# A change to a kernel

A Trainium2 kernel in raw Bass for eight cores. Each change is traced through the code before it is run; then its result is given, and at the end why.

## The reference

~~~python
import math
import jax, jax.numpy as jnp
from jax import lax
import numpy as np
D_MODEL = 1024
BATCH = 16
SEQ = 2048
DEPTH = 1
MIX_WIDTH = D_MODEL
ATTN_WIDTH = D_MODEL // 2
SGU_WIDTH = MIX_WIDTH - ATTN_WIDTH
HEAD_DIM = 64
N_HEADS = ATTN_WIDTH // HEAD_DIM
N_KV = 2
GQ = N_HEADS // N_KV
KV_WIDTH = N_KV * HEAD_DIM
WINDOW = 128
BLK = 128
SGU_GROUPS = 8
SGU_GROUP_DIM = SGU_WIDTH // SGU_GROUPS
CHUNK = 128
D_FF = ((8 * D_MODEL // 3) + 127) // 128 * 128
CONV_WIDTH = 3
PLE_DIM = 256
IN_WIDTH = ATTN_WIDTH + 2 * KV_WIDTH + 2 * SGU_WIDTH
RMS_EPS = 1e-6
LN_EPS = 1e-5
NEG_INF = -1e30
kernel_name = "hymba_style_swa_sgu_convffn_ple_encoder"
def rmsnorm(x, g):
    xf = x.astype(jnp.float32)
    y = xf * lax.rsqrt(jnp.mean(xf * xf, axis=-1, keepdims=True) + RMS_EPS)
    return (y * g.astype(jnp.float32)).astype(x.dtype)
def layernorm(x, g, b):
    xf = x.astype(jnp.float32)
    mu = jnp.mean(xf, axis=-1, keepdims=True)
    var = jnp.mean(jnp.square(xf - mu), axis=-1, keepdims=True)
    y = (xf - mu) * lax.rsqrt(var + LN_EPS)
    return (y * g.astype(jnp.float32) + b.astype(jnp.float32)).astype(x.dtype)
def alibi_slopes(n_heads):
    return jnp.exp2(-8.0 * jnp.arange(1, n_heads + 1, dtype=jnp.float32) / n_heads)
def band_blocks(t, nb):
    b = t.shape[0]
    tp = jnp.pad(t, ((0, 0), (BLK, BLK), (0, 0), (0, 0)))
    tp = tp.reshape(b, nb + 2, BLK, t.shape[2], t.shape[3])
    return jnp.concatenate([tp[:, :-2], tp[:, 1:-1], tp[:, 2:]], axis=2)
def windowed_gqa(q, k, v, sink):
    b, s = q.shape[0], q.shape[1]
    nb = s // BLK
    qb = q.reshape(b, nb, BLK, N_KV, GQ, HEAD_DIM)
    kb = band_blocks(k, nb)
    vb = band_blocks(v, nb)
    scores = jnp.einsum('bnqkgd,bnskd->bnkgqs', qb, kb).astype(jnp.float32)
    scores = scores * (HEAD_DIM ** -0.5)
    qi = jnp.arange(BLK)[:, None]
    kj = jnp.arange(3 * BLK)[None, :]
    dist = jnp.abs(qi + BLK - kj)
    key_pos = jnp.arange(nb)[:, None] * BLK - BLK + jnp.arange(3 * BLK)[None, :]
    valid = (dist <= WINDOW)[None] & ((key_pos >= 0) & (key_pos < s))[:, None, :]
    slopes = alibi_slopes(N_HEADS).reshape(N_KV, GQ)
    bias = -slopes[:, :, None, None] * dist.astype(jnp.float32)
    scores = jnp.where(valid[None, :, None, None], scores + bias[None, None], NEG_INF)
    sink_l = sink.astype(jnp.float32).reshape(N_KV, GQ)[None, None, :, :, None, None]
    m = jnp.maximum(jnp.max(scores, axis=-1, keepdims=True), sink_l)
    e = jnp.exp(scores - m)
    denom = jnp.sum(e, axis=-1, keepdims=True) + jnp.exp(sink_l - m)
    probs = (e / denom).astype(v.dtype)
    o = jnp.einsum('bnkgqs,bnskd->bnqkgd', probs, vb)
    return o.reshape(b, s, N_HEADS * HEAD_DIM)
def chunked_sgu(zu, zv, ln_g, ln_b, w_s, b_s):
    b, s = zu.shape[0], zu.shape[1]
    nc = s // CHUNK
    u = jax.nn.gelu(zu, approximate=True)
    vv = layernorm(jax.nn.gelu(zv, approximate=True), ln_g, ln_b)
    vv = vv.reshape(b, nc, CHUNK, SGU_GROUPS, SGU_GROUP_DIM)
    mixed = jnp.einsum('hts,bnshc->bnthc', w_s, vv) + b_s.T[None, None, :, :, None]
    return u * mixed.reshape(b, s, SGU_WIDTH)
def dwconv3_centred(h, w, bias):
    hp = jnp.pad(h, ((0, 0), (1, 1), (0, 0)))
    return hp[:, :-2] * w[0] + hp[:, 1:-1] * w[1] + hp[:, 2:] * w[2] + bias
def setup_inputs(seed: int = 0) -> dict:
    key = jax.random.key(seed)
    ks = jax.random.split(key, 24)
    f32 = jnp.float32
    nrm = lambda k, shape, scale: jax.random.normal(k, shape, f32) * scale
    gain = lambda k, shape: 1.0 + 0.02 * jax.random.normal(k, shape, f32)
    return {
        "x": jax.random.normal(ks[0], (BATCH, SEQ, D_MODEL), f32),
        "p": jax.random.normal(ks[1], (DEPTH, BATCH, SEQ, PLE_DIM), f32),
        "g_mix": gain(ks[2], (DEPTH, D_MODEL)),
        "w_in": nrm(ks[3], (DEPTH, D_MODEL, IN_WIDTH), D_MODEL ** -0.5),
        "attn_sink": nrm(ks[4], (DEPTH, N_HEADS), 0.5),
        "sgu_ln_g": gain(ks[5], (DEPTH, SGU_WIDTH)),
        "sgu_ln_b": nrm(ks[6], (DEPTH, SGU_WIDTH), 0.02),
        "sgu_w": nrm(ks[7], (DEPTH, SGU_GROUPS, CHUNK, CHUNK), CHUNK ** -0.5),
        "sgu_b": 1.0 + nrm(ks[8], (DEPTH, SGU_GROUPS, CHUNK), 0.02),
        "g_attn_out": gain(ks[9], (DEPTH, ATTN_WIDTH)),
        "g_sgu_out": gain(ks[10], (DEPTH, SGU_WIDTH)),
        "w_out": nrm(ks[11], (DEPTH, MIX_WIDTH, D_MODEL), MIX_WIDTH ** -0.5),
        "g_ffn": gain(ks[12], (DEPTH, D_MODEL)),
        "w_up": nrm(ks[13], (DEPTH, D_MODEL, 2 * D_FF), D_MODEL ** -0.5),
        "conv_w": nrm(ks[14], (DEPTH, CONV_WIDTH, D_FF), CONV_WIDTH ** -0.5),
        "conv_b": nrm(ks[15], (DEPTH, D_FF), 0.02),
        "w_down": nrm(ks[16], (DEPTH, D_FF, D_MODEL), D_FF ** -0.5),
        "g_ple": gain(ks[17], (DEPTH, D_MODEL)),
        "w_ple_gate": nrm(ks[18], (DEPTH, D_MODEL, D_MODEL), D_MODEL ** -0.5),
        "w_ple_proj": nrm(ks[19], (DEPTH, PLE_DIM, D_MODEL), PLE_DIM ** -0.5),
        "g_final": gain(ks[20], (D_MODEL,)),
    }
def reference(x, p, g_mix, w_in, attn_sink, sgu_ln_g, sgu_ln_b, sgu_w, sgu_b,
              g_attn_out, g_sgu_out, w_out, g_ffn, w_up, conv_w, conv_b, w_down,
              g_ple, w_ple_gate, w_ple_proj, g_final):
    b, s, _ = x.shape
    h = x
    splits = [ATTN_WIDTH, ATTN_WIDTH + KV_WIDTH, ATTN_WIDTH + 2 * KV_WIDTH,
              ATTN_WIDTH + 2 * KV_WIDTH + SGU_WIDTH]
    for i in range(DEPTH):
        a = rmsnorm(h, g_mix[i])
        z = a @ w_in[i]
        q, k, v, zu, zv = jnp.split(z, splits, axis=-1)
        q = q.reshape(b, s, N_HEADS, HEAD_DIM)
        k = k.reshape(b, s, N_KV, HEAD_DIM)
        v = v.reshape(b, s, N_KV, HEAD_DIM)
        attn_o = windowed_gqa(q, k, v, attn_sink[i])
        sgu_o = chunked_sgu(zu, zv, sgu_ln_g[i], sgu_ln_b[i], sgu_w[i], sgu_b[i])
        merged = jnp.concatenate([rmsnorm(attn_o, g_attn_out[i]),
                                  rmsnorm(sgu_o, g_sgu_out[i])], axis=-1)
        h = h + merged @ w_out[i]
        c = rmsnorm(h, g_ffn[i])
        gate, val = jnp.split(c @ w_up[i], 2, axis=-1)
        gate = dwconv3_centred(gate, conv_w[i], conv_b[i])
        h = h + (jax.nn.gelu(gate, approximate=True) * val) @ w_down[i]
        pg = jax.nn.sigmoid(rmsnorm(h, g_ple[i]) @ w_ple_gate[i])
        h = h + (p[i] @ w_ple_proj[i]) * pg
    return rmsnorm(h, g_final)
~~~

## The kernel

This version passes the check below. Parts that the changes do not touch are left out, as marked.

~~~python
import numpy as np
import concourse.bass as bass
import concourse.mybir as mybir
from concourse.bass_utils import run_bass_kernel_spmd
dt = mybir.dt
AF = mybir.ActivationFunctionType
ALU = mybir.AluOpType
F32, BF16 = dt.float32, dt.bfloat16
ESZ = {dt.float32: 4, dt.bfloat16: 2, dt.uint8: 1, dt.int32: 4, dt.uint32: 4,
       dt.float16: 2, dt.uint16: 2, dt.int16: 2}
GRAN = 64
SCRATCH = 4096
SB_BYTES = 219 * 1024
NLANE = 8
class Op:
    __slots__ = ("src", "idx", "issuer", "emit", "waits", "signals", "clock", "inc", "what")
class Sched:
# ... lines 18 to 38 left out
        self.psum = nc.alloc_psum_tensor("ps", [128, 8, 512], dt.float32)
        self.ps_rr = 0
        self.n_waits = 0
    def sb_view(self, off, shape, dtype):
        n = int(np.prod(shape))
        nb = n * ESZ[dtype]
        assert off % ESZ[dtype] == 0 and off + nb <= SB_BYTES, (off, nb)
        v = self.big[:, off:off + nb].bitcast(dtype)
        if len(shape) == 2:
            v = v.rearrange("p (a b) -> p a b", a=shape[0])
        elif len(shape) == 3:
            v = v.rearrange("p (a b c) -> p a b c", a=shape[0], b=shape[1])
        return v
    def ps_pair(self):
        b = 2 * (self.ps_rr % 4)
        self.ps_rr += 1
        return b
    def ps_bank(self, b, dtype=dt.float32):
# ... lines 57 to 76 left out
    def _record(self, src, issuer, emit, reads, writes, inc, deps=(), what=None):
        op = Op()
        op.src, op.issuer, op.emit, op.inc = src, issuer, emit, inc
# ... lines 80 to 84 left out
        wg = [self._granules(ap) for ap in writes]
        wg = wg + [g for g in rg if g[0]]
        rg = [g for g in rg if not g[0]]
        for (ps, a, b) in rg:
            np.maximum(need, self.sbW[a:b].max(axis=0), out=need)
        for (ps, a, b) in wg:
# ... lines 91 to 103 left out
        for s in np.nonzero(need > know)[0]:
# ... lines 105 to 107 left out
            waits.append((sname, int(need[s])))
# ... lines 109 to 114 left out
        for (ps, a, b) in rg:
            self.sbR[a:b, si] = op.idx
        for (ps, a, b) in wg:
# ... lines 118 to 126 left out
    def dma(self, q, out, in_, after=(), deps=(), **kw):
        lane = self.lanes[q][self.lane_rr[q] % NLANE]
        self.lane_rr[q] += 1
        reads = ([in_] if "DRam" not in type(in_.tensor).__name__ else []) + list(after)
        writes = [out] if "DRam" not in type(out.tensor).__name__ else []
        op = self._record(lane, q, lambda e: e.dma_start(out=out, in_=in_, **kw), reads, writes, 16, deps=deps, what=("dma", (out, in_), {}))
        op.signals = True
        return op
    def emit_all(self, final_wait_ops=()):
# ... lines 136 to 147 left out
        with ExitStack() as st:
            sems = {s: st.enter_context(nc.semaphore(f"s_{s}")) for s in used}
            block = st.enter_context(nc.Block())
            def run(ename):
                def body(e):
                    for o in self.stream[ename]:
# ... lines 154 to 156 left out
                        if o.signals:
                            ins.then_inc(sems[o.src], o.inc)
                    if ename == "sp":
                        for o in final_wait_ops:
                            e.wait_ge(sems[o.src], cnt[o.src][o.idx])
# ... lines 162 to 167 left out
class Ring:
    def __init__(self, views):
        self.v = views
        self.i = 0
    def next(self):
        r = self.v[self.i % len(self.v)]
        self.i += 1
        return r
D = 1024
SEQ = 2048
NSEQ = 2
NTOK = NSEQ * SEQ
NBLK = NTOK // 128
NPAIR = NBLK // 2
SB = SEQ // 128
DFF = 2816
NFC = 22
PW = 256
UPG = [(0, 4), (4, 4), (8, 4), (12, 4), (16, 3), (19, 3)]
RMS_EPS = 1e-6
LN_EPS = 1e-5
CK, CV, CZ = 512, 640, 768
WIN_COLS = 1792
def build_nc():
    nc = bass.Bass("TRN2", target_bir_lowering=False, dynamic_dma_scratch_size=SCRATCH)
# ... lines 193 to 206 stand in the diff
    ind_d = din("ind16", [16, 512])
    wsT_d = din("wsT", [128, 8 * 128])
    dtab_d = din("dtab", [128, 3 * 128])
    ident_d = din("ident", [128, 128])
    sink_d = din("sink", [8])
    lng_d = din("lng", [512])
    lnb_d = din("lnb", [512])
# ... lines 214 to 220 stand in the diff
        return S.op(eng, lambda e: getattr(e, fname)(*args, **kw), reads=r, writes=w, what=(fname, args, kw))
    def alloc(shape, dtype, align=64):
        n = int(np.prod(shape)) * ESZ[dtype]
        off = (top[0] + align - 1) // align * align
        top[0] = off + n
        assert top[0] <= SB_BYTES, f"SBUF overflow {top[0]}"
        return S.sb_view(off, shape, dtype)
    W_OFF = 0
    U_OFF = 45056
    Y_OFF = U_OFF + 19 * 4096
    G_OFF = U_OFF + 22 * 4096
    C_OFF = G_OFF + 20480
    wina = S.sb_view(W_OFF, [8, CZ], BF16)
    winb = S.sb_view(W_OFF + 8 * CZ * 2, [8, 1024], BF16)
    wout = S.sb_view(W_OFF + 8 * WIN_COLS * 2, [8, D], BF16)
    dn = S.sb_view(W_OFF, [NFC, D], BF16)
    upgs, upvs = [], []
    for (c0, G) in UPG:
        o = U_OFF + c0 * 4096
        upgs.append(S.sb_view(o, [8, G * 128], BF16))
        upvs.append(S.sb_view(o + 8 * G * 128 * 2, [8, G * 128], BF16))
    wg = S.sb_view(G_OFF, [8, D], BF16)
    wp = S.sb_view(G_OFF + 16384, [2, D], BF16)
    top[0] = C_OFF
    ident = alloc([128], BF16)
    gvec = alloc([32], F32)
    convp = alloc([NFC, 4], F32)
    nhalf = alloc([16], F32)
# ... lines 249 to 289 stand in the diff
        I("pool", "tensor_tensor", dst, t, nhalf[:, 0:k], ALU.pow, r=[t, nhalf], w=[dst])
    def ps(b, k=1):
        return S.psum[:, b:b + k, :].rearrange("p a b -> p (a b)")
    def scale_rows(wv, gcol):
# ... lines 294 to 335 stand in the diff
        pend.append((count[0] + k, fn))
    def flush(limit):
        while True:
            due = [p for p in pend if p[0] <= limit]
            if not due:
                return
            for p in due:
                pend.remove(p)
                p[1]()
    def job(fn, *a):
        flush(count[0])
# ... lines 347 to 369 stand in the diff
    for va in va_r:
        I("dve", "memset", va[:, :, :, 64:65], 1.0, w=[va])
    I("act", "activation", expsink[:, :], sinkb[:, :], AF.Exp, r=[sinkb], w=[expsink])
    for j in range(3):
# ... lines 374 to 400 stand in the diff
        b = S.ps_pair()
        pk, pv = ps(b), ps(b + 1)
        xT = xT_r[i % 2]
# ... lines 404 to 410 stand in the diff
            ts = slice(bb * 128, (bb + 1) * 128)
# ... lines 412 to 418 stand in the diff
              rs[:, bb:bb + 1], None, ALU.mult, r=[pv, rs], w=[va[:, bb, :, :]])
    qslot = {}
    def Q(i, half):
        if half == 0:
            qslot[i] = S.ps_pair()
        b = qslot[i]
        pq = ps(b + half)
        xT = xT_r[i % 2]
        for cc in range(2):
            c = 2 * half + cc
            for k in range(8):
                I("pe", "matmul", pq[:, cc * PW:(cc + 1) * PW], wina[:, k, c * 128:(c + 1) * 128], xT[:, k, :], start=(k == 0), stop=(k == 7),
                  r=[wina[:, k, c * 128:(c + 1) * 128], xT[:, k, :]], w=[pq])
# ... lines 432 to 465 stand in the diff
            g, c = h // 4, h % 4
# ... lines 467 to 474 stand in the diff
        den, rden = st[:, 0:8], st[:, 8:16]
        den4 = den.rearrange("p (g h) -> p g h", g=2)
# ... lines 477 to 487 stand in the diff
        st = stat_ring.next()
        def sq():
            I("act", "activation", dst[:, :], src[:, :], AF.Square, accum_out=st[:, 0:1], r=[src], w=[st[:, 0:1], dst])
            pool_rstd(st[:, 1:2], st[:, 0:1], 512, RMS_EPS)
            I("pool", "tensor_scalar", dst[:, :], src[:, :], st[:, 1:2], 1.0, ALU.mult, ALU.mult, r=[src, st[:, 1:2]], w=[dst])
        later(2, sq)
    gv_of, nn_of = {}, {}
    def UVZ(n):
        i, bb = n // 2, n % 2
        b = S.ps_pair()
        xT, ts = xblk(i, bb)
        for half in range(2):
            c0 = half * 512
            for k in range(8):
                I("pe", "matmul", ps(b + half), xT[:, k, ts], winb[:, k, c0:c0 + 512], start=(k == 0), stop=(k == 7),
                  r=[xT[:, k, ts], winb[:, k, c0:c0 + 512]], w=[ps(b + half)])
        gvu = gvu_r.next()
        gv_of[n] = gvu
        rs = rsx_r[i % 4][:, bb:bb + 1]
        I("act", "activation", gvu[:, :], ps(b, 2), AF.Gelu_apprx_tanh, scale=rs, r=[ps(b, 2), rs], w=[gvu])
        st = stat_ring.next()
# ... lines 509 to 515 stand in the diff
            I("dve", "bn_stats", bst, gv, r=[gv], w=[bst])
            I("dve", "bn_aggr", mv, bst, r=[bst], w=[mv])
            pool_rstd(rln, mv[:, 1:2], 1, LN_EPS)
            I("dve", "scalar_tensor_tensor", t2[:, :], gv, mv[:, 0:1], lng_bc[:, :], ALU.subtract, ALU.mult,
              r=[gv, mv, lng_bc], w=[t2])
        def bfn():
            I("dve", "scalar_tensor_tensor", nn[:, :], t2[:, :], rln, lnb_bc[:, :], ALU.mult, ALU.add,
              r=[t2, rln, lnb_bc], w=[nn])
        later(1, a)
        later(2 if bb == 0 else 4, bfn)
    def MIX(n):
        i, bb = n // 2, n % 2
        psb = ps(S.ps_pair())
        nn = nn_of.pop(n)
        for hh in range(8):
            cs = slice(hh * 64, (hh + 1) * 64)
            I("pe", "matmul", psb[:, cs], wsT[:, hh, :], nn[:, cs], start=(hh == 0), stop=False, skip_group_check=True,
              r=[wsT[:, hh, :], nn[:, cs]], w=[psb])
# ... lines 534 to 540 stand in the diff
    def transp(src, dst, b, c0):
        pb = ps(b).bitcast(BF16)
        for c in range(len(src)):
            s = src[c]
            I("pe", "transpose", pb[:, (c0 + c) * 128:(c0 + c + 1) * 128], s, ident[:, :], r=[s, ident], w=[ps(b)])
        return pb
    def T(n):
        b = S.ps_pair()
        aos, sgs = aos_of.pop(n), sgs_r[n % 2]
        src = [aos[:, c * 128:(c + 1) * 128] for c in range(4)] + [sgs[:, c * 128:(c + 1) * 128] for c in range(4)]
        pb = transp(src, None, b, 0)
        mT = mT_r.next()
        mT_of[n] = mT
        I("dve", "tensor_copy", mT[:, :, :], pb.rearrange("p (c t) -> p c t", c=8), r=[ps(b)], w=[mT])
    st_of = {}
    def OUT(n):
        b = S.ps_pair()
        mT = mT_of.pop(n)
        for half in range(2):
            hs = slice(half * 512, (half + 1) * 512)
# ... lines 561 to 582 stand in the diff
    def norm_to(src, dst, dstw):
        st = stat_ring.next()
        I("act", "activation", dst[:, :], src[:, :], AF.Square, accum_out=st[:, 0:1], r=[src], w=[st[:, 0:1], dst])
        pool_rstd(st[:, 1:2], st[:, 0:1], D, RMS_EPS)
        I("pool", "tensor_scalar", dst[:, :], src[:, :], st[:, 1:2], 1.0, ALU.mult, ALU.mult, r=[src, st[:, 1:2]], w=[dst])
# ... lines 588 to 594 stand in the diff
        w, bb = b // 2, b % 2
        cb = cb_of.pop(b)
        p = S.ps_pair()
        pb = transp([cb[:, c * 128:(c + 1) * 128] for c in range(8)], None, p, 0)
        cT = cT_r[w % 2]
        o = 1 + bb * 128
        I("act", "activation", cT[:, :, o:o + 128], pb.rearrange("p (c t) -> p c t", c=8), AF.Copy, r=[ps(p)], w=[cT[:, :, o:o + 128]])
        oth = cT_r[(w + 1) % 2]
        if bb == 0:
            if w % WPS == 0:
                I("dve", "memset", cT[:, :, 0:1], 0.0, w=[cT[:, :, 0:1]])
            else:
                I("dve", "tensor_copy", cT[:, :, 0:1], oth[:, :, PW:PW + 1], r=[oth[:, :, PW:PW + 1]], w=[cT[:, :, 0:1]])
                I("dve", "tensor_copy", oth[:, :, PW + 1:PW + 2], cT[:, :, 1:2], r=[cT[:, :, 1:2]], w=[oth[:, :, PW + 1:PW + 2]])
        elif w % WPS == WPS - 1:
            I("dve", "memset", cT[:, :, PW + 1:PW + 2], 0.0, w=[cT[:, :, PW + 1:PW + 2]])
    tail_u = [None]
    def U(w, ci):
        gi = max(g for g in range(6) if UPG[g][0] <= ci)
# ... lines 614 to 643 left out
    def load_hR(b):
        assert len(live) < 4
        live.append(b)
        hR = hR_r.next()
        hR_of[b] = hR
        S.dma("sp", hR[:, :], h_d[b * 128:(b + 1) * 128, :], deps=[st_of[b]])
    def DN(b, half):
        bb = b % 2
        if half == 0:
            dslot[b] = S.ps_pair()
        p = dslot[b]
        hs = slice(half * 512, (half + 1) * 512)
        for ci in range(NFC):
            u = uT[:, ci, bb * 128:(bb + 1) * 128]
            I("pe", "matmul", ps(p + half), u, dn[:, ci, hs], start=(ci == 0), stop=(ci == NFC - 1),
              r=[u, dn[:, ci, hs]], w=[ps(p + half)])
        if half == 1:
            hR = hR_of[b]
# ... lines 662 to 669 stand in the diff
        norm_to(hR_of[b], db, None)
    def TD(b):
        db = db_of.pop(b)
        p = S.ps_pair()
        pb = transp([db[:, c * 128:(c + 1) * 128] for c in range(8)], None, p, 0)
        dT = dT_r.next()
        dT_of[b] = dT
        I("dve", "tensor_copy", dT[:, :, :], pb.rearrange("p (c t) -> p c t", c=8), r=[ps(p)], w=[dT])
    out_stores = []
    def P3(b):
        w, bb = b // 2, b % 2
        dT = dT_of.pop(b)
        pT = pT_r[w % 2]
# ... lines 683 to 696 left out
        I("act", "activation", sg[:, :], ps(p, 2), AF.Tanh, scale=0.5, r=[ps(p, 2)], w=[sg])
        I("dve", "scalar_tensor_tensor", sg[:, :], sg[:, :], 1.0, ps(q, 2), ALU.add, ALU.mult, r=[sg, ps(q, 2)], w=[sg])
        I("dve", "scalar_tensor_tensor", hR[:, :], sg[:, :], 0.5, hR[:, :], ALU.mult, ALU.add, r=[sg, hR], w=[hR])
        st = stat_ring.next()
        def sq():
            jk = sg[:, 0:D // 2].bitcast(BF16)
            I("act", "activation", jk, hR[:, :], AF.Square, accum_out=st[:, 0:1], r=[hR], w=[st[:, 0:1], jk])
            pool_rstd(st[:, 1:2], st[:, 0:1], D, RMS_EPS)
        def fin():
            I("dve", "scalar_tensor_tensor", hR[:, :], hR[:, :], st[:, 1:2], gfin_bc[:, :], ALU.mult, ALU.mult,
              r=[hR, st[:, 1:2], gfin_bc], w=[hR])
            out_stores.append(S.dma("sp", out_d[b * 128:(b + 1) * 128, :], hR[:, :]))
# ... lines 709 to 826 stand in the diff
_NC_CACHE = {}
def _host_layout(inp):
    f = np.float32
    w_in = np.asarray(inp["w_in"][0], f)
# ... lines 831 to 837 stand in the diff
    gvec = np.ascontiguousarray(np.concatenate([pk(inp["g_mix"][0]), pk(inp["g_ffn"][0]), pk(inp["g_ple"][0]), pk(g_mrg)], axis=1))
    cw = np.concatenate([np.asarray(inp["conv_w"][0], f), np.asarray(inp["conv_b"][0], f)[None]], axis=0)
    convp = np.ascontiguousarray(cw.reshape(4, NFC, 128).transpose(2, 1, 0).reshape(128, NFC * 4))
    bs8 = np.ascontiguousarray(np.asarray(inp["sgu_b"][0], f))
    ind16 = np.ascontiguousarray(np.tile(np.kron(np.eye(8, dtype=f), np.ones((1, 64), f)), (2, 1)))
    wsT = np.ascontiguousarray(np.asarray(inp["sgu_w"][0], f).transpose(2, 0, 1).reshape(128, 8 * 128))
    s_ = np.arange(128)[:, None, None]
    j_ = np.arange(3)[None, :, None]
    q_ = np.arange(128)[None, None, :]
# ... lines 847 to 858 stand in the diff
        "lng": np.ascontiguousarray(inp["sgu_ln_g"][0], dtype=f),
        "lnb": np.ascontiguousarray(inp["sgu_ln_b"][0], dtype=f),
        "gfin": np.ascontiguousarray(inp["g_final"], dtype=f),
    }
def kernel(**inputs):
    x = np.asarray(inputs["x"], np.float32)
    p = np.asarray(inputs["p"], np.float32)[0]
    common = _host_layout(inputs)
    if "nc" not in _NC_CACHE:
        _NC_CACHE["nc"] = build_nc()
    nc = _NC_CACHE["nc"]
    in_maps = []
    for c in range(8):
# ... lines 872 to 879 stand in the diff
~~~

## The check

Each version is built for the chip and then run in the instruction-level simulator with its race detector on. The run must end, and the outputs must be finite and agree with the reference within bounds. A version can fail by a data race, a semaphore race, a deadlock, NaN or inf, wrong values, a read of memory that it has not written, or a refusal by the build. The simulator fills memory that was never written with NaN and refuses most reads of bytes that still belong to an earlier tile.

## Change 1, to the kernel above

~~~diff
--- before.py
+++ after.py
@@ -193,14 +193,15 @@
     def din(name, shape):
         return nc.dram_tensor(name, list(shape), F32, kind="ExternalInput").ap()
     x_d = din("x", [NTOK, D])
-    xT_d = din("xT", [NSEQ, D, SEQ])
-    pT_d = din("pT", [NSEQ, 256, SEQ])
-    win_d = din("w_in_r", [D, WIN_COLS])
-    wout_d = din("w_out", [D, D])
-    wup_d = din("w_up", [D, 2 * DFF])
-    wdn_d = din("w_down", [DFF, D])
-    wpg_d = din("w_pg", [D, D])
-    wpp_d = din("w_pp", [256, D])
+    xT_d = din("xT", [NPAIR, 128, 8 * PW])
+    pT_d = din("pT", [NPAIR, 128, 2 * PW])
+    wina_d = din("w_in_a", [128, 8 * CZ])
+    winb_d = din("w_in_b", [128, 8 * 1024])
+    wout_d = din("w_out", [128, 8 * D])
+    wup_d = din("w_up", [128, 16 * DFF])
+    wdn_d = din("w_down", [128, NFC * D])
+    wpg_d = din("w_pg", [128, 8 * D])
+    wpp_d = din("w_pp", [128, 2 * D])
     gvec_d = din("gvec", [128, 32])
     convp_d = din("convp", [128, NFC * 4])
     bs8_d = din("bs8", [8, 128])
@@ -214,7 +215,6 @@
     gfin_d = din("gfin", [D])
     out_d = nc.dram_tensor("out", [NTOK, D], F32, kind="ExternalOutput").ap()
     h_d = nc.dram_tensor("hmid", [NTOK, D], F32, kind="Internal").ap()
-    rs_d = nc.dram_tensor("rsx", [NTOK, 1], F32, kind="Internal").ap()
     S = Sched(nc)
     top = [0]
     def I(eng, fname, *args, r=(), w=(), **kw):
@@ -249,41 +249,44 @@
     stat_ring = Ring([alloc([16], F32) for _ in range(24)])
     X_OFF = top[0]
     g_mix, g_ffn, g_ple, g_mrg = gvec[:, 0:8], gvec[:, 8:16], gvec[:, 16:24], gvec[:, 24:32]
-    xs_r = Ring([alloc([D], F32) for _ in range(2)])
+    x_r = [alloc([D], F32) for _ in range(8)]
     xT_r = [alloc([8, PW], BF16) for _ in range(2)]
-    rsb_r = [alloc([PW], F32) for _ in range(3)]
+    top[0] += 128
+    qT_r = [alloc([4, PW], BF16)]
+    junk = alloc([D], BF16)
+    R_OFF = top[0]
+    rsb_r = [alloc([PW], F32) for _ in range(2)]
+    expb = alloc([3, D], BF16)
+    qT_r.append(alloc([4, PW], BF16))
+    kz_r = [alloc([2, PW], BF16) for _ in range(2)]
+    va_r = [alloc([2, 2, 65], BF16) for _ in range(2)]
+    aos_r = [alloc([512], BF16) for _ in range(2)]
+    sgs_r = [alloc([512], BF16)]
+    mT_r = Ring([alloc([8, 128], BF16) for _ in range(2)])
     rsx_r = [alloc([4], F32) for _ in range(4)]
-    junk = alloc([D], BF16)
-    expb = alloc([3, D], BF16)
-    expsink = alloc([8], F32)
-    sinkb = alloc([8], F32)
-    qT_r = [alloc([4, PW], BF16) for _ in range(2)]
-    kz_r = [alloc([2, PW], BF16) for _ in range(3)]
-    va_r = [alloc([2, 2, 65], BF16) for _ in range(3)]
-    ao_r = Ring([alloc([512], F32) for _ in range(2)])
-    aos_r = Ring([alloc([512], BF16) for _ in range(2)])
-    sgs_r = [alloc([512], BF16) for _ in range(2)]
-    mT_r = Ring([alloc([8, 128], BF16) for _ in range(2)])
-    xr_r = Ring([alloc([D], F32) for _ in range(2)])
-    E_OFF = top[0]
-    E_r = Ring([alloc([3, D], BF16) for _ in range(1)])
     X_END = top[0]
     top[0] = Y_OFF
     gvu_r = Ring([alloc([D], F32) for _ in range(2)])
-    t2_r = Ring([alloc([512], F32) for _ in range(1)])
+    t2 = alloc([512], F32)
     nn_r = Ring([alloc([512], BF16) for _ in range(2)])
-    sgo_r = Ring([alloc([512], F32) for _ in range(2)])
+    sgo = alloc([512], F32)
+    ao = sgo
     wsT = alloc([8, 128], BF16)
     lng_bc = alloc([512], F32)
     lnb_bc = alloc([512], F32)
     bs2x = alloc([128], BF16)
     ind16 = alloc([512], BF16)
-    E_r.v.append(alloc([3, D], BF16))
-    assert top[0] <= C_OFF, top[0]
-    dtab = S.sb_view(E_OFF, [3, 128], F32)
-    bsf = S.sb_view(E_OFF + 1536, [128], F32)
-    bsd = S.sb_view(E_OFF + 2048, [128], F32)
-    bslo = S.sb_view(E_OFF + 2560, [128], BF16)
+    ones = alloc([128], BF16)
+    E_r = Ring([alloc([D], BF16) for _ in range(4)])
+    dg = alloc([4, 128], BF16)
+    rsh_r = [alloc([2], BF16) for _ in range(2)]
+    rsl_r = [alloc([2], F32) for _ in range(2)]
+    expsink = alloc([8], F32)
+    sinkb = alloc([8], F32)
+    sgs_r.append(alloc([512], BF16))
+    assert top[0] <= C_OFF, top[0] - C_OFF
+    dtab = E_r.v[0].bitcast(F32)[:, 0:384].rearrange("p (j q) -> p j q", j=3)
+    bsf, bsd, bslo = E_r.v[1].bitcast(F32)[:, 0:128], E_r.v[1].bitcast(F32)[:, 128:256], E_r.v[2][:, 0:128]
     def pool_rstd(dst, ss, n, eps, k=1):
         t = stat_ring.next()[:, 0:k]
         I("pool", "tensor_scalar", t, ss, 1.0 / n, eps, ALU.mult, ALU.add, r=[ss], w=[t])
@@ -294,42 +297,33 @@
         I("dve", "tensor_scalar", wv, wv, gcol, None, ALU.mult, r=[wv, gcol], w=[wv])
     def wdma(dst, src):
         S.dma("pool", dst, src)
-    def kp(src):
-        return src.rearrange("(k p) n -> p k n", p=128)
-    def load_xs(b):
-        xs = xs_r.next()
-        S.dma("sp", xs[:, :], x_d[b * 128:(b + 1) * 128, :])
-        return xs
+    def wk(dst, src, k0, k1, n):
+        wdma(dst[:, k0:k1, :], src[:, k0 * n:k1 * n].rearrange("p (k n) -> p k n", n=n))
+    def load_x(n):
+        S.dma("sp", x_r[n % 8][:, :], x_d[n * 128:(n + 1) * 128, :])
     def load_xT(i):
-        s, t0 = (2 * i) // SB, ((2 * i) % SB) * 128
-        wdma(xT_r[i % 2][:, :, :], kp(xT_d[s, :, t0:t0 + PW]))
-    xss_of = {}
+        wdma(xT_r[i % 2][:, :, :], xT_d[i].rearrange("p (k t) -> p k t", k=8))
     def stats_x(i):
-        xss_of[i] = [load_xs(2 * i + bb) for bb in range(2)]
-    def stats_y(i):
-        xss = xss_of.pop(i)
-        rsx = rsx_r[i % 4]
+        rsx, rsh, rsl = rsx_r[i % 4], rsh_r[i % 2], rsl_r[i % 2]
         st = stat_ring.next()
         for bb in range(2):
-            xs = xss[bb]
+            xs = x_r[(2 * i + bb) % 8]
             ss = st[:, bb:bb + 1]
             I("act", "activation", junk[:, :], xs[:, :], AF.Square, accum_out=ss, r=[xs], w=[ss, junk])
         pool_rstd(rsx[:, 0:2], st[:, 0:2], D, RMS_EPS, 2)
+        I("pool", "tensor_copy", rsh[:, :], rsx[:, 0:2], r=[rsx], w=[rsh])
+        I("pool", "tensor_tensor", rsl[:, :], rsx[:, 0:2], rsh[:, :], ALU.subtract, r=[rsx, rsh], w=[rsl])
         I("pool", "tensor_scalar", rsx[:, 2:4], rsx[:, 0:2], 0.125, 1.0, ALU.mult, ALU.mult, r=[rsx[:, 0:2]], w=[rsx[:, 2:4]])
-        later(3, lambda: stats_z(i))
-    def stats_z(i):
-        rsx = rsx_r[i % 4]
-        ops = []
         for bb in range(2):
-            b = 2 * i + bb
-            ops.append(S.dma("sp", rs_d[b * 128:(b + 1) * 128, :], rsx[:, bb:bb + 1]))
-        src = rs_d[2 * i * 128:2 * i * 128 + PW, :].rearrange("t o -> (t o)").partition_broadcast(128)
-        S.dma("sp", rsb_r[i % 3][:, :], src, deps=ops)
-    xr_of = {}
-    def load_xr(n):
-        xr = xr_r.next()
-        xr_of[n] = xr
-        S.dma("sp", xr[:, :], x_d[n * 128:(n + 1) * 128, :])
+            I("pool", "tensor_scalar", dg[:, bb, :], ident[:, :], rsx[:, bb:bb + 1], 1.0, ALU.mult, ALU.mult, r=[ident, rsx], w=[dg[:, bb, :]])
+            I("pool", "tensor_scalar", dg[:, 2 + bb, :], ident[:, :], rsl[:, bb:bb + 1], 1.0, ALU.mult, ALU.mult, r=[ident, rsl], w=[dg[:, 2 + bb, :]])
+    def RB(i):
+        b = S.ps_pair()
+        for hl in range(2):
+            I("pe", "matmul", ps(b)[:, 0:PW], ones[:, :], dg[:, 2 * hl:2 * hl + 2, :].rearrange("p a b -> p (a b)"),
+              start=(hl == 0), stop=(hl == 1), r=[ones, dg[:, 2 * hl:2 * hl + 2, :]], w=[ps(b)])
+        rsb = rsb_r[i % 2]
+        I("dve", "tensor_copy", rsb[:, :], ps(b)[:, 0:PW], r=[ps(b)], w=[rsb])
     pend = []
     count = [0]
     def later(k, fn):
@@ -347,23 +341,23 @@
         fn(*a)
         count[0] += 1
     I("pool", "memset", nhalf[:, :], -0.5, w=[nhalf])
+    I("pool", "memset", ones[:, :], 1.0, w=[ones])
+    for n in range(2):
+        load_x(n)
+    S.dma("sp", gvec[:, :], gvec_d)
+    wdma(ident[:, :], ident_d)
     load_xT(0)
-    for kk in range(0, 8, 4):
-        wdma(wina[:, kk:kk + 4, :], kp(win_d[kk * 128:(kk + 4) * 128, 0:CZ]))
-    for kk in range(0, 8, 4):
-        wdma(winb[:, kk:kk + 4, :], kp(win_d[kk * 128:(kk + 4) * 128, CZ:WIN_COLS]))
-    S.dma("sp", gvec[:, :], gvec_d)
-    stats_x(0)
+    for k in range(0, 8, 4):
+        wk(wina, wina_d, k, k + 4, CZ)
     S.dma("sp", sinkb[:, :], sink_d.partition_broadcast(128))
-    S.dma("sp", dtab[:, :, :], dtab_d.rearrange("p (j q) -> p j q", j=3))
+    S.dma("sp", dtab, dtab_d.rearrange("p (j q) -> p j q", j=3))
     S.dma("sp", bsf[0:8, :], bs8_d)
     S.dma("sp", bsf[8:16, :], bs8_d)
+    for n in range(2, 4):
+        load_x(n)
     S.dma("sp", lng_bc[:, :], lng_d.partition_broadcast(128))
     S.dma("sp", lnb_bc[:, :], lnb_d.partition_broadcast(128))
-    stats_y(0)
-    pend.pop()
-    stats_z(0)
-    stats_x(1)
+    S.dma("sp", convp[:, :, :], convp_d.rearrange("p (c f) -> p c f", f=4))
     for kz in kz_r:
         I("dve", "memset", kz[64:128, 0, :], 0.0, w=[kz[:, 0, :]])
         I("dve", "memset", kz[0:64, 1, :], 0.0, w=[kz[:, 1, :]])
@@ -374,27 +368,28 @@
         for h in range(8):
             dst = expb[:, j, h * 128:(h + 1) * 128]
             I("act", "activation", dst, dtab[:, j, :], AF.Exp, scale=-(2.0 ** (-(h + 1))), r=[dtab[:, j, :]], w=[dst])
+    stats_x(0)
+    for k in range(0, 8, 4):
+        wk(winb, winb_d, k, k + 4, 1024)
+    load_xT(1)
+    wdma(wsT[:, :, :], wsT_d.rearrange("p (h t) -> p h t", h=8))
+    wdma(ind16[0:16, :], ind_d)
+    wk(wout, wout_d, 0, 4, D)
+    wk(wout, wout_d, 4, 8, D)
+    for k in range(8):
+        scale_rows(wina[:, k, :], g_mix[:, k:k + 1])
     I("dve", "tensor_copy", bs2x[0:16, :], bsf[0:16, :], r=[bsf], w=[bs2x])
     I("dve", "tensor_tensor", bsd[0:16, :], bsf[0:16, :], bs2x[0:16, :], ALU.subtract, r=[bsf, bs2x], w=[bsd])
     I("dve", "tensor_copy", bslo[0:16, :], bsd[0:16, :], r=[bsd], w=[bslo])
     S.dma("sp", bs2x[8:16, :], bslo[8:16, :])
-    for k in range(8):
-        scale_rows(wina[:, k, :], g_mix[:, k:k + 1])
-    load_xT(1)
-    wdma(wsT[:, :, :], wsT_d.rearrange("p (h t) -> p h t", h=8))
-    wdma(ind16[0:16, :], ind_d)
-    wdma(ident[:, :], ident_d)
-    for kk in range(0, 8, 4):
-        wdma(wout[:, kk:kk + 4, :], kp(wout_d[kk * 128:(kk + 4) * 128, :]))
-    S.dma("sp", convp[:, :, :], convp_d.rearrange("p (c f) -> p c f", f=4))
     def up_load(gi, part):
         c0, G = UPG[gi]
         dst = (upgs, upvs)[part][gi]
-        o = part * DFF + c0 * 128
-        wdma(dst[:, :, :], kp(wup_d[:, o:o + G * 128]))
+        o = c0 * 2048 + part * G * 1024
+        wdma(dst[:, :, :], wup_d[:, o:o + G * 1024].rearrange("p (k n) -> p k n", k=8))
     def up_scale(gi, part, k):
         dst = (upgs, upvs)[part][gi]
-        scale_rows(dst[:, k, :], g_ffn[:, k:k + 1])
+        I("pool", "tensor_scalar", dst[:, k, :], dst[:, k, :], g_ffn[:, k:k + 1], 1.0, ALU.mult, ALU.mult, r=[dst[:, k, :], g_ffn], w=[dst[:, k, :]])
     def xblk(i, bb):
         return xT_r[i % 2], slice(bb * 128, (bb + 1) * 128)
     def KV(i):
@@ -404,7 +399,7 @@
         for k in range(8):
             I("pe", "matmul", pk[:, 0:PW], wina[:, k, CK:CK + 128], xT[:, k, :], start=(k == 0), stop=(k == 7),
               r=[wina[:, k, CK:CK + 128], xT[:, k, :]], w=[pk])
-        kz = kz_r[i % 3]
+        kz = kz_r[i % 2]
         I("act", "activation", kz[0:64, 0, :], pk[0:64, 0:PW], AF.Copy, r=[pk], w=[kz[:, 0, :]])
         I("act", "activation", kz[64:128, 1, :], pk[64:128, 0:PW], AF.Copy, r=[pk], w=[kz[:, 1, :]])
         for bb in range(2):
@@ -412,7 +407,7 @@
             for k in range(8):
                 I("pe", "matmul", pv[:, ts], xT[:, k, ts], wina[:, k, CV:CV + 128], start=(k == 0), stop=(k == 7),
                   r=[wina[:, k, CV:CV + 128], xT[:, k, ts]], w=[pv])
-        va = va_r[i % 3]
+        va = va_r[i % 2]
         rs = rsx_r[i % 4]
         for bb in range(2):
             I("dve", "tensor_scalar", va[:, bb, :, 0:64], pv[:, bb * 128:(bb + 1) * 128].rearrange("p (g d) -> p g d", g=2),
@@ -432,34 +427,32 @@
         if half == 1:
             pqq = ps(b, 2).rearrange("p (c t) -> p c t", c=4)
             qT = qT_r[i % 2]
-            rsb = rsb_r[i % 3]
+            rsb = rsb_r[i % 2]
             I("dve", "tensor_tensor", qT[:, :, :], pqq, rsb[:, :].unsqueeze(1).to_broadcast([128, 4, PW]), ALU.mult,
               r=[ps(b, 2), rsb], w=[qT])
     Ebuf = {}
     def js_of(n):
         return [j for j in range(3) if n // SB == (n - 1 + j) // SB]
     def SC(n, j):
-        if n not in Ebuf:
-            Ebuf[n] = E_r.next()
         if j not in js_of(n):
             return
-        E = Ebuf[n]
+        E = E_r.next()
+        Ebuf[n, j] = E
         kb = n - 1 + j
         b = S.ps_pair()
         qT = qT_r[(n // 2) % 2]
-        kz = kz_r[(kb // 2) % 3]
+        kz = kz_r[(kb // 2) % 2]
         qs = slice((n % 2) * 128, (n % 2) * 128 + 128)
         ks = slice((kb % 2) * 128, (kb % 2) * 128 + 128)
         for g in range(2):
             I("pe", "matmul", ps(b + g), kz[:, g, ks], qT[:, :, qs], start=True, stop=True,
               r=[kz[:, g, ks], qT[:, :, qs]], w=[ps(b + g)])
         rs8 = rsx_r[(kb // 2) % 4][:, 2 + kb % 2:3 + kb % 2]
-        I("act", "activation", E[:, j, :], ps(b, 2), AF.Exp, scale=rs8, r=[ps(b, 2), rs8], w=[E[:, j, :]])
-        later(1, lambda: I("dve", "tensor_tensor", E[:, j, :], E[:, j, :], expb[:, j, :], ALU.mult,
-                           r=[E[:, j, :], expb[:, j, :]], w=[E[:, j, :]]))
+        I("act", "activation", E[:, :], ps(b, 2), AF.Exp, scale=rs8, r=[ps(b, 2), rs8], w=[E])
+        later(1, lambda: I("dve", "tensor_tensor", E[:, :], E[:, :], expb[:, j, :], ALU.mult,
+                           r=[E, expb[:, j, :]], w=[E]))
     aos_of = {}
     def PV(n):
-        E = Ebuf.pop(n)
         b = S.ps_pair()
         js = js_of(n)
         for h in range(8):
@@ -467,8 +460,8 @@
             o = ps(b + g)[:, c * 65:(c + 1) * 65]
             for j in js:
                 kb = n - 1 + j
-                va = va_r[(kb // 2) % 3][:, kb % 2, g, :]
-                e = E[:, j, h * 128:(h + 1) * 128]
+                va = va_r[(kb // 2) % 2][:, kb % 2, g, :]
+                e = Ebuf[n, j][:, h * 128:(h + 1) * 128]
                 I("pe", "matmul", o, e, va, start=(j == js[0]), stop=(j == js[-1]), r=[e, va], w=[o])
         pd = S.psum[:, b:b + 2, 0:260].rearrange("p g (h d) -> p g h d", d=65)
         st = stat_ring.next()
@@ -477,11 +470,10 @@
         I("dve", "tensor_tensor", den4, pd[:, :, :, 64], expsink[:, :].rearrange("p (g h) -> p g h", g=2), ALU.add,
           r=[ps(b, 2), expsink], w=[den])
         I("dve", "reciprocal", rden, den, r=[den], w=[rden])
-        ao = ao_r.next()
         I("dve", "tensor_tensor", ao[:, :].rearrange("p (g h d) -> p g h d", g=2, h=4), pd[:, :, :, 0:64],
           rden.rearrange("p (g h) -> p g h", g=2).unsqueeze(3).to_broadcast([128, 2, 4, 64]), ALU.mult,
           r=[ps(b, 2), rden], w=[ao])
-        aos = aos_r.next()
+        aos = aos_r[n % 2]
         aos_of[n] = aos
         rms_scale(ao, aos)
     def rms_scale(src, dst):
@@ -509,7 +501,6 @@
         st2 = stat_ring.next()
         bst, mv, rln = st[:, 0:6], st[:, 8:10], st2[:, 0:1]
         gv = gvu[:, 0:512]
-        t2 = t2_r.next()
         nn = nn_r.next()
         nn_of[n] = nn
         def a():
@@ -534,7 +525,6 @@
         I("pe", "matmul", psb[:, :], bs2x[0:16, :], ind16[0:16, :], start=False, stop=True, skip_group_check=True,
           r=[bs2x, ind16], w=[psb])
         gvu = gv_of.pop(n)
-        sgo = sgo_r.next()
         I("dve", "tensor_tensor", sgo[:, :], psb, gvu[:, 512:1024], ALU.mult, r=[psb, gvu], w=[sgo])
         rms_scale(sgo, sgs_r[n % 2])
     mT_of = {}
@@ -561,22 +551,31 @@
             for k in range(8):
                 I("pe", "matmul", ps(b + half), mT[:, k, :], wout[:, k, hs], start=(k == 0), stop=(k == 7),
                   r=[mT[:, k, :], wout[:, k, hs]], w=[ps(b + half)])
-        xr = xr_of.pop(n)
+        xr = x_r[n % 8]
         I("dve", "tensor_tensor", xr[:, :], ps(b, 2), xr[:, :], ALU.add, r=[ps(b, 2), xr], w=[xr])
-        st_of[n] = S.dma("sp", h_d[n * 128:(n + 1) * 128, :], xr[:, :])
+        def store():
+            st_of[n] = S.dma("sp", h_d[n * 128:(n + 1) * 128, :], xr[:, :])
+        later(2, store)
+        if n + 8 < NBLK:
+            later(6, lambda: load_x(n + 8))
     top[0] = X_OFF
     hA_r = Ring([alloc([D], F32) for _ in range(2)])
+    cb_r = Ring([alloc([D], BF16) for _ in range(2)])
+    cb_x = [S.sb_view(top[0] + 2048 * j, [D], BF16) for j in range(2)]
+    uT = alloc([NFC, PW], BF16)
+    pT_r = [alloc([2, PW], BF16)]
+    top[0] = X_OFF + 6 * 4096
+    gfin_bc = alloc([D], F32)
+    sg = alloc([D], F32)
     cT_r = [alloc([8, PW + 2], BF16) for _ in range(2)]
-    cb_r = Ring([alloc([D], BF16) for _ in range(2)])
-    gfin_bc = alloc([D], F32)
+    top[0] = X_OFF + 8 * 4096 + 2 * 4096 + 128
     t1_r = Ring([alloc([PW], F32) for _ in range(2)])
     ge_r = Ring([alloc([PW], BF16) for _ in range(2)])
-    uT = alloc([NFC, PW], BF16)
+    pT_r.append(alloc([2, PW], BF16))
+    top[0] = R_OFF
+    hR_r = Ring([alloc([D], F32) for _ in range(4)])
     db_r = Ring([alloc([D], BF16) for _ in range(1)])
     dT_r = Ring([alloc([8, 128], BF16) for _ in range(1)])
-    pT_r = [alloc([2, PW], BF16) for _ in range(2)]
-    sg = alloc([D], F32)
-    hR_r = Ring([alloc([D], F32) for _ in range(4)])
     NW = NTOK // PW
     WPS = SEQ // PW
     cb_of = {}
@@ -588,7 +587,7 @@
     def prepA(b):
         hA = hA_r.next()
         S.dma("sp", hA[:, :], h_d[b * 128:(b + 1) * 128, :], deps=[st_of[b]])
-        cb = cb_r.next()
+        cb = cb_r.next() if b not in (2, 3) else cb_x[b - 2]
         cb_of[b] = cb
         later(2, lambda: norm_to(hA, cb, None))
     def prepT(b):
@@ -662,8 +661,7 @@
             I("dve", "tensor_tensor", hR[:, :], ps(p, 2), hR[:, :], ALU.add, r=[ps(p, 2), hR], w=[hR])
     db_of, dT_of = {}, {}
     def load_pT(w):
-        s, t0 = w // WPS, (w % WPS) * PW
-        wdma(pT_r[w % 2][:, :, :], kp(pT_d[s, :, t0:t0 + PW]))
+        wdma(pT_r[w % 2][:, :, :], pT_d[w].rearrange("p (k t) -> p k t", k=2))
     def p3A(b):
         db = db_r.next()
         db_of[b] = db
@@ -709,118 +707,105 @@
             live.remove(b)
         later(1, sq)
         later(3, fin)
-    fill = []
-    for gi in range(5):
-        for part in range(2):
-            fill.append(lambda gi=gi, part=part: up_load(gi, part))
+    fill = [lambda gi=gi, part=part: up_load(gi, part) for gi in range(5) for part in range(2)]
     sc_fill = [lambda gi=gi, part=part, k=k: up_scale(gi, part, k) for gi in range(5) for part in range(2) for k in range(8)]
-    load_xr(0)
-    load_xr(1)
-    ready = [0]
+    loaded = [0]
     def ok(n):
         return 0 <= n < NBLK
+    def dn_load(c0, c1):
+        wk(dn, wdn_d, c0, c1, D)
     for i in range(NPAIR + 2):
         new = i < NPAIR
         a, b = 2 * i - 1, 2 * i
-        order = [(SC, a, 0), (KV, i), (MIX, b - 2), (T, a - 2), (SC, a, 1), (Q, i, 0), (Q, i, 1), (SC, a, 2), (OUT, a - 2),
-                 (MIX, b - 1), (SC, b, 0), (PV, a), (T, b - 2), (UVZ, b), (SC, b, 1), (OUT, b - 2), (SC, b, 2),
-                 (UVZ, b + 1), (PV, b)]
+        order = [(SC, a, 0), (RB, i), (KV, i), (MIX, b - 2), (SC, a, 1), (T, a - 2), (Q, i, 0), (Q, i, 1), (SC, a, 2),
+                 (MIX, b - 1), (T, b - 2), (OUT, a - 2), (SC, b, 0), (PV, a), (SC, b, 1), (OUT, b - 2), (SC, b, 2),
+                 (UVZ, b), (PV, b), (UVZ, b + 1)]
+        if i == NPAIR:
+            order = [(SC, a, 0), (prepT, 0), (MIX, b - 2), (SC, a, 1), (prepT, 1), (T, a - 2), (MIX, b - 1), (OUT, a - 2),
+                     (T, b - 2), (PV, a), (prepT, 2), (OUT, b - 2), (prepT, 3)]
+        if i == NPAIR + 1:
+            order = [(U, 0, 0), (T, a - 2), (U, 0, 1), (OUT, a - 2)]
         m = 0
         for jb in order:
-            if not (new if jb[0] in (KV, Q) else ok(jb[1])):
+            if not (new if jb[0] in (KV, Q, RB) else jb[0] in (U, prepT) or ok(jb[1])):
                 continue
             job(*jb)
             m += 1
-            if jb[0] is KV and i == 0:
+            if i == 0 and jb[0] is Q and jb[2] == 1:
                 for k in range(8):
                     scale_rows(winb[:, k, :], g_mix[:, k:k + 1])
-            if jb[0] is OUT and ok(jb[1] + 2):
-                later(2, lambda n=jb[1] + 2: load_xr(n))
-            if m % 3 == 1 and len(sc_fill) > 8 * (10 - ready[0]):
+            if i == 1 and jb == (SC, b, 0):
+                for k in range(8):
+                    scale_rows(wout[:, k, :], g_mrg[:, k:k + 1])
+            if m == 9 and i + 1 < NPAIR:
+                stats_x(i + 1)
+            if m % 3 == 1 and 8 * loaded[0] + len(sc_fill) > 80:
                 sc_fill.pop(0)()
         if i == 0:
-            stats_y(1)
-            stats_x(2)
-            for k in range(8):
-                scale_rows(wout[:, k, :], g_mrg[:, k:k + 1])
+            for n in range(4, 8):
+                load_x(n)
         if i + 2 < NPAIR:
             load_xT(i + 2)
-            later(4, lambda i=i: stats_y(i + 2))
-        if i + 3 < NPAIR:
-            later(5, lambda i=i: stats_x(i + 3))
-        ready[0] = 10 - len(fill)
-        if fill:
+        loaded[0] = 10 - len(fill)
+        if fill and i > 0:
             fill.pop(0)()
+        if i == NPAIR - 2:
+            later(4, lambda: prepA(0))
+            later(9, lambda: prepA(1))
         if i == NPAIR - 1:
-            for c in ((0, 7), (7, 14)):
-                wdma(dn[:, c[0]:c[1], :], wdn_d[c[0] * 128:c[1] * 128, :].rearrange("(c p) n -> p c n", p=128))
+            dn_load(0, 7)
+            dn_load(7, 14)
+            later(1, lambda: prepA(2))
+            later(4, lambda: prepA(3))
         if i == NPAIR:
-            for b in range(2):
-                prepA(b)
+            for part in range(2):
+                up_load(5, part)
+    later(3, lambda: S.dma("sp", gfin_bc[:, :], gfin_d.partition_broadcast(128)))
     while sc_fill:
         sc_fill.pop(0)()
-    flush(1 << 30)
-    for part in range(2):
-        up_load(5, part)
-    wdma(dn[:, 14:22, :], wdn_d[14 * 128:22 * 128, :].rearrange("(c p) n -> p c n", p=128))
-    for kk in range(0, 8, 4):
-        wdma(wg[:, kk:kk + 4, :], kp(wpg_d[kk * 128:(kk + 4) * 128, :]))
-    wdma(wp[:, :, :], kp(wpp_d))
-    S.dma("sp", gfin_bc[:, :], gfin_d.partition_broadcast(128))
-    for b in range(2):
-        prepT(b)
-    for b in range(2, 4):
-        prepA(b)
-    flush(1 << 30)
-    for b in range(2, 4):
-        prepT(b)
+    later(3, lambda: dn_load(14, 22))
+    later(4, lambda: wk(wg, wpg_d, 0, 8, D))
+    later(4, lambda: wk(wp, wpp_d, 0, 2, D))
     late = [lambda part=part, k=k: up_scale(5, part, k) for part in range(2) for k in range(8)]
     late2 = [lambda k=k: scale_rows(wg[:, k, :], g_ple[:, k:k + 1]) for k in range(8)]
-    for w in range(NW + 1):
-        up = w < NW
-        if up:
-            for ci in range(NFC):
-                if ci == 4:
-                    for b in (2 * w, 2 * w + 1):
-                        load_hR(b)
-                    load_pT(w)
-                if ci == 3 and w >= 1:
-                    p3A(2 * w - 2)
-                if ci in (6, 12) and 2 * (w + 2) < NBLK:
-                    prepA(2 * (w + 2) + (ci == 12))
-                job(U, w, ci)
-                if w == 0 and 10 <= ci < 18:
-                    late.pop(0)()
-                    late.pop(0)()
-                if w == 1 and 6 <= ci < 14:
-                    late2.pop(0)()
+    for w in range(NW):
+        for ci in range(2 if w == 0 else 0, NFC):
+            if ci == 4:
+                for b in (2 * w, 2 * w + 1):
+                    load_hR(b)
+                load_pT(w)
+            if ci == 3 and w >= 1:
+                p3A(2 * w - 2)
+            if ci in (6, 12) and 2 * (w + 2) < NBLK:
+                prepA(2 * (w + 2) + (ci == 12))
+            job(U, w, ci)
+            if w == 0 and 8 <= ci < 16:
+                late.pop(0)()
+                late.pop(0)()
+            if w == 1 and 6 <= ci < 14:
+                late2.pop(0)()
+        last = w == NW - 1
         seqs = []
         if w >= 1:
             seqs.append((TD, 2 * w - 2))
-        if up:
-            seqs.append((DN, 2 * w, 0))
-        if w + 2 < NW:
+        seqs.append((DN, 2 * w, 0))
+        if not last and w + 2 < NW:
             seqs.append((prepT, 2 * (w + 2)))
-        if up:
-            seqs.append((DN, 2 * w, 1))
-        if w >= 1:
-            seqs.append((P3, 2 * w - 2))
-            seqs.append((TD, 2 * w - 1))
-        if up:
-            seqs.append((DN, 2 * w + 1, 0))
+        seqs.append((DN, 2 * w, 1))
+        if w >= 1 and not last:
+            seqs += [(P3, 2 * w - 2), (TD, 2 * w - 1)]
+        seqs.append((DN, 2 * w + 1, 0))
         if w + 2 < NW:
             seqs.append((prepT, 2 * (w + 2) + 1))
-        if up:
-            seqs.append((DN, 2 * w + 1, 1))
-        if w >= 1:
+        seqs.append((DN, 2 * w + 1, 1))
+        if last:
+            seqs += [(P3, 2 * w - 2), (TD, 2 * w - 1), (P3, 2 * w - 1), (TD, 2 * w), (P3, 2 * w), (TD, 2 * w + 1), (P3, 2 * w + 1)]
+        elif w >= 1:
             seqs.append((P3, 2 * w - 1))
         for jb in seqs:
             job(*jb)
-            if jb[0] is TD and jb[1] % 2 == 0:
+            if jb[0] is TD and jb[1] + 1 < NBLK and (jb[1] % 2 == 0 or last):
                 p3A(jb[1] + 1)
-        if w == NW - 1:
-            p3A(2 * w)
-            flush(1 << 30)
     flush(1 << 30)
     S.emit_all(out_stores)
     return nc
@@ -831,7 +816,17 @@
     q, k, v = w_in[:, 0:512], w_in[:, 512:640], w_in[:, 640:768]
     zu, zv = w_in[:, 768:1280], w_in[:, 1280:1792]
     q4 = q.reshape(D, 2, 4, 64).transpose(0, 2, 1, 3).reshape(D, 512)
-    w_in_r = np.ascontiguousarray(np.concatenate([q4, k, v, zv, zu], axis=1))
+    w_in_a = np.concatenate([q4, k, v], axis=1)
+    w_in_b = np.concatenate([zv, zu], axis=1)
+    def kp(w):
+        w = np.asarray(w, f)
+        return np.ascontiguousarray(w.reshape(-1, 128, w.shape[1]).transpose(1, 0, 2).reshape(128, -1))
+    w_up = np.asarray(inp["w_up"][0], f)
+    ups = []
+    for (c0, G) in UPG:
+        for part in range(2):
+            o = part * DFF + c0 * 128
+            ups.append(kp(w_up[:, o:o + G * 128]))
     def pk(vec):
         return np.asarray(vec, f).reshape(8, 128).T
     g_mrg = np.concatenate([np.asarray(inp["g_attn_out"][0], f), np.asarray(inp["g_sgu_out"][0], f)])
@@ -847,12 +842,9 @@
     dist = np.abs(q_ + 128 - (j_ * 128 + s_)).astype(f)
     dtab = np.ascontiguousarray(np.where(dist <= 128, dist, f(1e6)).astype(f).reshape(128, 384))
     return {
-        "w_in_r": w_in_r,
-        "w_out": np.ascontiguousarray(inp["w_out"][0], dtype=f),
-        "w_up": np.ascontiguousarray(inp["w_up"][0], dtype=f),
-        "w_down": np.ascontiguousarray(inp["w_down"][0], dtype=f),
-        "w_pg": np.ascontiguousarray(inp["w_ple_gate"][0], dtype=f),
-        "w_pp": np.ascontiguousarray(inp["w_ple_proj"][0], dtype=f),
+        "w_in_a": kp(w_in_a), "w_in_b": kp(w_in_b), "w_out": kp(inp["w_out"][0]),
+        "w_up": np.ascontiguousarray(np.concatenate(ups, axis=1)),
+        "w_down": kp(inp["w_down"][0]), "w_pg": kp(inp["w_ple_gate"][0]), "w_pp": kp(inp["w_ple_proj"][0]),
         "gvec": gvec, "convp": convp, "bs8": bs8, "ind16": ind16, "wsT": wsT, "dtab": dtab,
         "ident": np.eye(128, dtype=f),
         "sink": np.ascontiguousarray(inp["attn_sink"][0], dtype=f),
@@ -872,8 +864,8 @@
         m = dict(common)
         xc = x[2 * c:2 * c + 2]
         m["x"] = np.ascontiguousarray(xc.reshape(NTOK, D))
-        m["xT"] = np.ascontiguousarray(xc.transpose(0, 2, 1))
-        m["pT"] = np.ascontiguousarray(p[2 * c:2 * c + 2].transpose(0, 2, 1))
+        m["xT"] = np.ascontiguousarray(xc.reshape(NPAIR, PW, 8, 128).transpose(0, 3, 2, 1).reshape(NPAIR, 128, 8 * PW))
+        m["pT"] = np.ascontiguousarray(p[2 * c:2 * c + 2].reshape(NPAIR, PW, 2, 128).transpose(0, 3, 2, 1).reshape(NPAIR, 128, 2 * PW))
         in_maps.append(m)
     res = run_bass_kernel_spmd(nc, in_maps, core_ids=list(range(8)))
     return np.concatenate([r["out"].reshape(NSEQ, SEQ, D) for r in res.results], axis=0).astype(np.float32)
~~~

### Trace

1. Hunks in order.
- DRAM inputs get partition-major shapes; `rs_d` goes.
- X/Y tiles: `x_r` 8 slots; `kz_r`, `va_r`, `rsb_r` 3→2; `ao = sgo`; `t2` single; E becomes four `[D]` slots; new `ones`, `dg`, `rsh`, `rsl`; `dtab`/`bsf`/`bslo` alias E slots.
- `stats_x` takes its squares on ScalarE and does the rest on Pool, `RB` broadcasts rstd through TensorE.
- Startup is reordered; `up_load` offsets change; `up_scale` moves to Pool.
- SC/PV/MIX use the new rings; OUT defers its store and reloads x.
- FFN tiles are laid over the X area; `cb_x` serves blocks 2 and 3.
- The job orders, prefetches and last-window tail change.
- Host packing follows the new layouts.

2. Y space, limit C_OFF − Y_OFF = 155648 − 122880 = 32768. gvu 8192, t2 10240, nn 12288, sgo 14336, wsT 16384, lng/lnb 20480, bs2x 20736, ind16 21760, ones 22016, E 30208, dg 31232, rsh/rsl 31488, expsink/sinkb 31616, sgs 32640. It fits.

3. X space, limit 224256. C_OFF 155648 plus ident, gvec, convp, nhalf and 24 stat tiles gives X_OFF = 158016. x_r 32768, xT 8192, pad 128, qT 2048, junk 2048: R_OFF = 203200. Then rsb 2048, expb 8192, qT 10240, kz 12288, va (520 bytes each, aligned) 13440 rounded, aos 15488, sgs 16512, mT 20608, four rsx end at 20816. The top is 224016, which is 240 bytes under.

4. FFN overlay, relative to X_OFF: hA 0–8192, cb to 12288, cb_x 12288–16384, uT 12288–23552, pT0 to 24576, gfin to 28672, sg to 32768, cT 32768–41056 (second starts at 36928), then from 41088 t1, ge and pT1 to 45184 = R_OFF. hR, db and dT take 20480 bytes from R_OFF. No live pair overlaps except cb_x with uT, tested in step 10.

5. Do host and device layouts agree? `kp` yields (p, k, n); `wk` slices `k0*n:k1*n`. For up, group (c0,G) holds 2·8·G·128 = 2048G columns, so `o = c0 * 2048 + part * G * 1024` matches; total 45056 = 16·2816. xT: reshape (16,256,8,128) transposed (0,3,2,1) gives pair, p, k, t. pT likewise. The Pool-queue loads cast fp32 to bf16, which the Trainium skill's DMA page assigns to GpSimd.

6. Does `RB` produce the broadcast? `dg[:, bb]` = diag of rstd rounded to bf16, `dg[:, 2+bb]` = diag of the residual `rsl`; ones.T @ dg sums one nonzero per column, hi then lo, 256 columns in one bank, start on the first only. `ones` is memset and `ident` loaded before `stats_x(0)`. GpSimd touches only SBUF here; DVE copies the bank out. dg is rewritten by `stats_x(i+1)` at m == 9, after RB(i) at position 2 (1 at i = 0). At i = 0 the jobs are RB, KV, Q, Q, SC×3, UVZ, PV, UVZ: m reaches 9 at PV(0), so stats_x(1) does run.

7. Are two kz/va slots enough? In trip i, SC(a,·) and PV(a) use blocks 2i−2..2i, SC(b,·) and PV(b) 2i−1..2i+1: pairs i−1 and i only. KV(i) replaces pair i−2. At n = 15/16 `js_of` drops the crossing block. Closed. Zero halves and the ones column are set for both slots before KV(0).

8. E ring of 4: a0,a1,a2,b0 take slots 0–3; PV(a) precedes b1, which takes slot 0, then b2 slot 1; PV(b) reads 3,0,1; the next a0 takes 2. The expb multiply comes one job later, before the PV concerned. dtab, bsf and bslo are consumed in code order before the first SC. Shared sgo/ao, full trip: MIX at 4, its square at 6; MIX at 10, square at 12; PV(a) at 14, square at 16; PV(b) at 19, square at next 1. Trip 16: MIX 3 → 5, MIX 7 → 9, PV(31) at 10 → 12. At i = 1: MIX(1) at 9 → 11, PV(1) at 12. No overwrite before use. t2: UVZ(b) `bfn` runs before UVZ(b+1), whose `a` comes later; nn of b+1 is ready at next position 4, while its MIX is at 10 (7 in trip 16).

9. x_r: OUT(n) uses slot n%8, stores two jobs later and loads n+8 after six. Is x there for stats? OUT(0) at i = 1, OUT(1) at i = 2 position 12 loads block 9 at 18; stats_x(4) needs 8 and 9 at i = 3, m = 9. Block 11 comes from OUT(3) at i = 3, read at i = 4. Blocks 4–7 load at the end of i = 0. Held. Loading winb scaling after Q(0,1) precedes UVZ(0); wout scaling at SC(2,0) precedes OUT(0).

10. Does prefetch trample live x? prepA(0) at i = 15 position 5 fills slot 0 (block 24, OUT at i = 13); prepA(1) fills slot 1 (block 25, stored i = 14). cb lies in slot 2: block 26 stored at i = 14 position 18. cb_x lies in slot 3: block 27 stored i = 15 position 14, cb_x written from i = 16 position 4. prepT(2), prepT(3) at 11 and 13 read cb_x before U(0,0) in trip 17 writes uT. uT reaches slot 5: block 29 stored at i = 16 position 10. Slot 6 (block 30) is stored before U(0,0); gfin loads after. sg (slot 7) is first written at w = 1. cT replaces xT after UVZ(31). U(0,0) needs cT0 column 257, copied by prepT(2). The body of U is left out; its t1/ge land on qT0 and junk, last used at i = 15 and i = 14.

11. Weights over old tiles: dn 0–14 covers bytes 0–28672 (wina, winb) after the last UVZ; dn 14–22 covers wout after OUT(31). up group 5 covers Y 0–12288 (gvu, t2, nn) after MIX(31). wg and wp come after T(31). up scaling: 7 pops a trip from i = 3 exhaust 80 by i = 14. Group 5 scales at w = 0, ci 8–15, before ci 19. late2 finishes before P3(0).

12. Tail at w = 15: DN(30), DN(31) finish before P3(28), TD(29), then p3A(30), P3(29), TD(30), p3A(31). Single db, dT, sg: TD reads db before the next p3A, P3 reads dT before the next TD, and the junk square on sg runs one job later. `live`: fin of the previous P3 runs at ci 2, before the loads at ci 4, so the count stays within 4.

13. Are cross-engine orders kept? Every new op lists its reads and writes to `_record`; h_d reloads carry `deps=[st_of[b]]`, defined by then. Removing rs_d removes its DRAM round trip together with its deps. Parts of `_record` and `_granules` are left out.

14. Weighing: the riskiest new access is the prefetch writing hA/cb_x over x_r while late OUT stores remain; `later(2, store)` and the trip numbers of step 10 close it. The 240-byte margin also closes. The forecast is a pass, with the unseen U body the remaining doubt.

Verdict before the run: it passes the check (chance of passing: 86 in 100).

### Result

The version passed the check. It also gave the right result on a Trainium2 chip.

## Why change 1 passed

A near version produced NaN or inf:

~~~text
NonfiniteError: ps has 219 nan elements, 0.167083740234375%
~~~

From that version to this one:

~~~diff
--- before.py
+++ after.py
@@ -562,4 +562,5 @@
     hA_r = Ring([alloc([D], F32) for _ in range(2)])
     cb_r = Ring([alloc([D], BF16) for _ in range(2)])
+    cb_x = [S.sb_view(top[0] + 2048 * j, [D], BF16) for j in range(2)]
     uT = alloc([NFC, PW], BF16)
     pT_r = [alloc([2, PW], BF16)]
@@ -587,5 +588,5 @@
         hA = hA_r.next()
         S.dma("sp", hA[:, :], h_d[b * 128:(b + 1) * 128, :], deps=[st_of[b]])
-        cb = cb_r.next()
+        cb = cb_r.next() if b not in (2, 3) else cb_x[b - 2]
         cb_of[b] = cb
         later(2, lambda: norm_to(hA, cb, None))
@@ -721,6 +722,6 @@
                  (UVZ, b), (PV, b), (UVZ, b + 1)]
         if i == NPAIR:
-            order = [(SC, a, 0), (prepT, 0), (MIX, b - 2), (SC, a, 1), (T, a - 2), (prepT, 1), (MIX, b - 1), (PV, a), (OUT, a - 2),
-                     (T, b - 2), (prepT, 2), (prepT, 3), (OUT, b - 2)]
+            order = [(SC, a, 0), (prepT, 0), (MIX, b - 2), (SC, a, 1), (prepT, 1), (T, a - 2), (MIX, b - 1), (OUT, a - 2),
+                     (T, b - 2), (PV, a), (prepT, 2), (OUT, b - 2), (prepT, 3)]
         if i == NPAIR + 1:
             order = [(U, 0, 0), (T, a - 2), (U, 0, 1), (OUT, a - 2)]
@@ -749,17 +750,16 @@
         if fill and i > 0:
             fill.pop(0)()
-        if i == NPAIR - 3:
-            later(8, lambda: prepA(0))
         if i == NPAIR - 2:
-            later(10, lambda: prepA(1))
+            later(4, lambda: prepA(0))
+            later(9, lambda: prepA(1))
         if i == NPAIR - 1:
             dn_load(0, 7)
             dn_load(7, 14)
-            later(4, lambda: prepA(2))
-            later(8, lambda: prepA(3))
+            later(1, lambda: prepA(2))
+            later(4, lambda: prepA(3))
         if i == NPAIR:
             for part in range(2):
                 up_load(5, part)
-            S.dma("sp", gfin_bc[:, :], gfin_d.partition_broadcast(128))
+    later(3, lambda: S.dma("sp", gfin_bc[:, :], gfin_d.partition_broadcast(128)))
     while sc_fill:
         sc_fill.pop(0)()
~~~

The weak point is the FFN prefetch laid over `x_r`. `hA_r` takes slots 0 and 1, and the `cb_r` pair takes slot 2 (bytes 8192 to 12288 from `X_OFF`), which holds block 26. `OUT(26)` is job 16 of trip 14, and its store comes at 18. The passing version registers `later(4, lambda: prepA(0))` at the end of trip 14, so `norm_to` writes that `cb` before job 7 of trip 15.

The near version registered `later(8, lambda: prepA(0))` under `i == NPAIR - 3`. `norm_to` then wrote slot 2 before job 11 of trip 14, and `OUT(26)` afterwards wrote its fp32 sum over the first `cb`. `prepT(0)` transposed those bytes as bf16. Half were fp32 low halves, whose exponent bits are all ones about once in 256: about 256 NaNs. The message's 219 at 0.167083740234375% implies 131072 elements, the size of the [128, 1024] bf16 view `pb` (a two-bank fp32 view `ps(b, 2)` has as many). It names only `ps`, so `prepT(0)` is likely.

The rule is from the code: the scheduler orders overlapping accesses as issued, so a misplaced reuse is no race but spoiled data. The same hunk also loaded `gfin_bc` into slot 6 before the deferred store of block 30; that effect alone is not run.

The trace in hindsight. The forecast was right. Step 10 decided it: prefetch slots and trip numbers, including "block 26 stored at i = 14 position 18", recount correctly. Steps 10 and 13 left the bodies of `U` and parts of `_record` and `_granules` open; the passing simulator run answers those doubts for the check, and the separate chip run gave the right result. Step 10 placed blocks 24 to 27 in slots 0 to 3 and their stores ahead of the writes, and for block 26 that is the margin the near version lacked, though it did not spell out how early a prefetch would spoil `cb`.

To carry over. When a later phase's tiles are laid over buffers still in use and work is deferred by job counts, compute the trip and job at which each new tile is first written, and check it against the last read, write and deferred store of the old tile. A tracker that orders accesses as issued will not catch a reuse issued too early.
